# A change to a kernel

A Trainium2 kernel in raw Bass. Each change is traced through the code before it is run; then its result is given, and at the end why.

## The inputs

From the reference program:

~~~python
D_MODEL = 1024
BATCH = 1
SEQ = 128
DEPTH = 4
DEC_BATCH = 1
DEC_SEQ = 256
PAST_LEN = 128
GRID_W = 64
N_MIXERS = 4
N_LAYERS_POOL = (DEPTH + 3) // 4
N_LAYERS_SSD = (DEPTH + 2) // 4
N_LAYERS_CONV = (DEPTH + 1) // 4
N_LAYERS_ATTN = DEPTH // 4
N_MOD = 6
EPS = 1e-6
POOL_WINDOWS = (2, 4, 8, 16)
POOL_GROUP = D_MODEL // len(POOL_WINDOWS)
SSD_D_INNER = 2 * D_MODEL
SSD_HEAD_DIM = 64
SSD_HEADS = SSD_D_INNER // SSD_HEAD_DIM
SSD_GROUPS = 8
SSD_STATE = 128
SSD_CONV = 3
SSD_CHUNK = 128
SSD_GN = SSD_GROUPS * SSD_STATE
SSD_CONV_DIM = SSD_D_INNER + 2 * SSD_GN
SSD_IN_DIM = SSD_D_INNER + SSD_CONV_DIM + 2 * SSD_HEADS
CONF_KERNEL = 31
ATTN_HEADS = 8
ATTN_KV_HEADS = 2
ATTN_HEAD_DIM = 128
ROPE_THETA = 10000.0
Q_BLOCK = 128
FFN_DIM = 2816
FFN_CONV = 3
kernel_name = 'hybrid_diffusion_prefix_trunk_step'
~~~

The reference program's inputs, by name, type and shape:

~~~text
x_prompt: float32 [1, 128, 1024]
x_sample: float32 [1, 256, 1024]
state_ssd: float32 [1, 1, 2, 32, 64, 128]
cache_k: float32 [1, 1, 128, 2, 128]
cache_v: float32 [1, 1, 128, 2, 128]
c: float32 [1, 1024]
c_ctx: float32 [1024]
w_mod: float32 [4, 1024, 6144]
b_mod: float32 [4, 6144]
norm_g: float32 [4, 4, 1024]
pool_w: float32 [1, 4, 256, 256]
pool_scale: float32 [1, 1024]
ssd_w_in: float32 [1, 1024, 6208]
ssd_conv_w: float32 [1, 3, 4096]
ssd_conv_b: float32 [1, 4096]
ssd_dt_bias: float32 [1, 2, 32]
ssd_a_log: float32 [1, 2, 32]
ssd_d: float32 [1, 2, 32]
ssd_norm_g: float32 [1, 2048]
ssd_w_out: float32 [1, 2048, 1024]
conf_w_in: float32 [1, 1024, 2048]
conf_b_in: float32 [1, 2048]
conf_dw: float32 [1, 31, 1024]
conf_dw_b: float32 [1, 1024]
conf_ln_g: float32 [1, 1024]
conf_ln_b: float32 [1, 1024]
conf_w_out: float32 [1, 1024, 1024]
conf_b_out: float32 [1, 1024]
attn_w_qkv: float32 [1, 1024, 1536]
attn_q_g: float32 [1, 128]
attn_k_g: float32 [1, 128]
attn_w_o: float32 [1, 1024, 1024]
ffn_w_in: float32 [4, 1024, 5632]
ffn_dw: float32 [4, 3, 5632]
ffn_dw_b: float32 [4, 5632]
ffn_w_out: float32 [4, 2816, 1024]
~~~

## The kernel

This version passes the check below. Parts that the changes do not touch are left out, as marked.

~~~python
from contextlib import ExitStack
import numpy as np
import concourse.bass as bass
from concourse import mybir
F32 = mybir.dt.float32
F32R = mybir.dt.float32r
BF16 = mybir.dt.bfloat16
ALU = mybir.AluOpType
ACT = mybir.ActivationFunctionType
AX = mybir.AxisListType
P = 128
D = 1024
KD = D // P
CTX, LAT = 128, 256
LAT0 = CTX + 1
COLS = CTX + 1 + LAT + 1
AT = [0, LAT0, LAT0 + P]
# ... lines 18 to 28 left out
SSD_HEADS, HEAD = 32, 64
GROUPS, STATE = 8, 128
HPG = SSD_HEADS // GROUPS
GW = HPG * HEAD
# ... lines 33 to 40 stand in the diff
DT_LEAST = 1e-37
TAPS31 = 31
REACH = TAPS31 // 2
CGAP = REACH + CTX + REACH + 1 + LAT + REACH
CGAP_AT = [REACH, 2 * REACH + 1 + CTX]
CONVOLVED = CGAP - TAPS31 + 1
CONV_DVE = 3
CONV_PE = KD - CONV_DVE
QUARTER = 4
LANES = P // QUARTER
TAP_GROUPS = -(-TAPS31 // QUARTER)
SHIFTED = CONVOLVED + QUARTER * (TAP_GROUPS - 1)
# ... lines 53 to 58 stand in the diff
C_TAPS = CONV_DVE * TAPS31
C_BIN = C_TAPS + CONV_PE * QUARTER * TAP_GROUPS
C_DWB, C_LNG, C_LNB, C_ALL = (C_BIN + k * KD for k in (2, 3, 4, 5))
AH, AKV, AD = 8, 2, 128
REP = AH // AKV
PAST = 128
# ... lines 65 to 88 left out
def plan():
# ... lines 90 to 101 left out
    for s in order:
# ... lines 103 to 106 left out
        for _ in range(s.chunks):
            owner.append(s)
            dve += not s.name.startswith("conf")
            dve_at.append(dve)
    return {s.name: s for s in order}, order, owner, dve_at
def mod_plan():
    total = 6 * DEPTH
    phases = [list(range(START_VECTORS))]
    while phases[-1][-1] + 1 < total:
        first = phases[-1][-1] + 1
        phases.append(list(range(first, min(first + END_VECTORS, total))))
    slot, uses, before, last, count = [], [], [], {}, {}
    for n, vectors in enumerate(phases):
        for i in range(MOD_PIECES * len(vectors)):
            s = i % (MOD_SLOTS if n else START_SLOTS)
            count[s] = count.get(s, 0) + 1
            slot.append(s)
            uses.append(count[s])
            before.append(last.get(s))
            last[s] = len(slot) - 1
    return phases, slot, uses, before
def build_trunk(nc, a, out):
# ... lines 129 to 131 left out
    with ExitStack() as ctx:
        def sb(name, shape, dt=F32, stack=ctx):
            return stack.enter_context(nc.sbuf_tensor(name, shape, dt))
        def sem(name):
# ... lines 136 to 141 stand in the diff
        raw = sb("raw", [P, SLOTS, WIDE])
        w_hi = sb("w_hi", [P, SLOTS, WIDE], F32R)
        w_lo = sb("w_lo", [P, SLOTS, WIDE], F32R)
        mod_raw = sb("mod_raw", [P, 2, 2 * D])
        gb = sb("gb", [P, 2, D])
        rowc = sb("rowc", [P, D])
        with ExitStack() as part:
# ... lines 149 to 172 left out
        with ExitStack() as part:
# ... lines 174 to 177 left out
        with ExitStack() as part:
# ... lines 179 to 182 left out
        with ExitStack() as part:
            mod_base = sb("mod_base", [P, MOD_SLOTS - 2, 2 * D], F32, part)
        with ExitStack() as part:
            sb("g_under", [P, KF, 2, COLS], F32, part)
            mod_acc = sb("mod_acc", [P, 2 * D], F32, part)
        with ExitStack() as part:
            sb("mod_row0_under", [P, len(WINDOWS), POOL_W], F32, part)
            mod_row0 = sb("mod_row0", [P, 2, 2 * D], F32, part)
        with ExitStack() as part:
            mod_y = []
            for i, count in enumerate((2, 3, 2)):
                with ExitStack() as under:
# ... lines 195 to 197 left out
        with ExitStack() as part:
            zt = sb("zt", [P, KI, COLS], F32, part)
            xbc = sb("xbc", [P, CONV_TILES, COLS], F32, part)
            state0 = sb("state0", [P, 2, 2, GW], F32, part)
# ... lines 202 to 205 left out
        with ExitStack() as part:
# ... lines 207 to 209 left out
        with ExitStack() as part:
            conf_tab = sb("conf_tab", [P, C_ALL], F32, part)
# ... lines 212 to 215 left out
            tap_diag = sb("tap_diag", [P, CONV_PE, QUARTER, TAP_GROUPS, LANES], F32, part)
            glu = sb("glu", [P, KD, GLU_W], F32, part)
            convolved = sb("convolved", [P, KD, CONVOLVED], F32, part)
        with ExitStack() as part:
# ... lines 220 to 234 left out
        glu_dram = nc.dram_tensor("glu_dram", [CONV_PE, P, GLU_W], F32, kind="Internal").ap()
        rows_dram = nc.dram_tensor("rows_dram", [2 + 2 * DEPTH, 16 * P], F32, kind="Internal").ap()
        g_hi, g_lo = g[:, :, 0, :], g[:, :, 1, :]
        flat_mod = mod_raw[:, :, :].rearrange("p s n -> p (s n)")
        flat_gb = gb[:, :, :].rearrange("p s n -> p (s n)")
        flat_wk = wk[:, :, :].rearrange("p s n -> p (s n)")
        flat_stage = stage[:, :, :, :].rearrange("p s k n -> p (s k n)")
# ... lines 242 to 257 stand in the diff
        ln_sq = flat_wk[:, 0:4 * CONVOLVED].rearrange("p (s n) -> p s n", s=4)
        ln_std = flat_stage[:, 0:CONVOLVED]
        ln_inv = flat_stage[:, 512:512 + CONVOLVED]
        pair = [ctx.enter_context(nc.psum_tensor(f"pair{i}", [P, 1024], F32)) for i in range(4)]
        def bank(i):
            return pair[i // 2][:, i % 2 * 512:(i % 2 + 1) * 512]
# ... lines 264 to 326 left out
        s_copied = sem("s_copied")
        s_cum = sem("s_cum")
        s_cexp = sem("s_cexp")
        s_seg = sem("s_seg")
        s_sum = sem("s_sum")
        s_rows = sem("s_rows")
        s_exp = sem("s_exp")
        s_w = sem("s_w")
# ... lines 335 to 338 left out
        s_y = sem("s_y")
# ... lines 340 to 348 left out
        ssd_std_ready = sem("ssd_std_ready")
        ssd_inv_ready = sem("ssd_inv_ready")
        conf_loaded = sem("conf_loaded")
# ... lines 352 to 357 stand in the diff
        pe_conv = sem("pe_conv")
        ln_sum = sem("ln_sum")
        ln_centred = sem("ln_centred")
# ... lines 361 to 399 left out
            return s.width if s.name.startswith("conf") else s.width // 2
        def event(t, c):
# ... lines 402 to 407 stand in the diff
        def last_unit(e):
            return e < event(2 * DEPTH - 1, 0)
# ... lines 410 to 422 left out
        def seg_bank(u, d):
            return bank((2, 3, 7)[(2 * u + d) % 3])
        def latent_step(v):
            return 3 * (v // 2) + 1 + v % 2
# ... lines 427 to 461 left out
        def _(sp):
# ... lines 463 to 478 left out
            def load_gate(t):
# ... lines 480 to 482 left out
                sp.dma_start(gb[:, :, :].rearrange("p s n -> p (s n)"),
                             rows_dram[2 + t:3 + t, :].broadcast_to([P, 2 * D])).then_inc(gb_loaded, 16)
# ... lines 485 to 491 left out
            sp.dma_start(rowc[:, :], a["pool_scale"].broadcast_to([P, D])).then_inc(loaded0, 16)
# ... lines 493 to 498 left out
            for r in range(2):
                sp.wait_ge(row_stored[r], 16)
                sp.dma_start(row0[:, r, :, :].rearrange("p s n -> p (s n)"),
                             rows_dram[r:r + 1, :].broadcast_to([P, 2 * D])).then_inc(row0_loaded, 16)
# ... lines 503 to 518 left out
            def scan_traffic():
                for g in range(GROUPS):
                    if g >= 2:
                        sp.wait_ge(s_y, 3 * (g - 2) + 3)
# ... lines 523 to 528 left out
                    if g >= 1:
                        sp.wait_ge(s_taken, 3 * (g - 1) + 1)
                        sp.dma_start(out["state"][:, :, (g - 1) * GW:g * GW], state_new).then_inc(state_stored, 16)
                sp.wait_ge(s_taken, 3 * (GROUPS - 1) + 1)
                sp.dma_start(out["state"][:, :, (GROUPS - 1) * GW:], state_new).then_inc(state_stored, 16)
# ... lines 534 to 537 left out
            for n, s in enumerate(order[1:], 1):
# ... lines 539 to 576 left out
                elif s.name == "conf_in":
                    load_to(s.n0 + 10)
                    load_gate(4)
                    sp.dma_start(rowc[:, :], a["conf_out_b"].broadcast_to([P, D])).then_inc(rowc_loaded, 16)
                    load_ends(4, 0, 1)
                    for k in range(CONV_PE):
# ... lines 583 to 620 left out
        def _(pool):
# ... lines 622 to 630 left out
            def unit_low(t, c):
                e, cols = event(t, c), slice(AT[c], AT[c] + P)
# ... lines 633 to 655 left out
            def scan_pool():
                for g, c, u, v in steps():
                    pool.wait_ge(s_copied, u + 1)
                    xt = turned[u % SCAN_SLOTS][:, P:P + GW].rearrange("p (h q) -> p h q", h=HPG)
                    if u:
                        pool.wait_ge(s_state, u)
                    for d in state_dirs(c):
                        h0 = d * SSD_HEADS + g * HPG
                        ins = pool.tensor_tensor(x_end[:, d, :].rearrange("p (h q) -> p h q", h=HPG), xt,
                                                 to_end[:, c, h0:h0 + HPG].unsqueeze(2).broadcast_to([P, HPG, HEAD]),
                                                 ALU.mult)
                    ins.then_inc(s_xend, 1)
# ... lines 668 to 674 stand in the diff
            def ssd_end():
                n0 = lin["ssd_out"].n0
                for m in range(KI):
                    low_to(n0 + SLOTS + max(0, m - 6) // 2)
                    pool.wait_ge(y_sq_ready, m + 1)
                    if m == 1:
                        pool.wait_ge(state_stored, 16 * GROUPS)
                        pool.tensor_tensor(ssd_sum, ssd_sq[:, 0, :], ssd_sq[:, 1, :], ALU.add).then_inc(y_sq_added, 1)
                    elif m:
                        pool.wait_ge(y_sq_added, m - 1)
                        pool.tensor_tensor(ssd_sum, ssd_sum, ssd_sq[:, m % 4, :], ALU.add).then_inc(y_sq_added, 1)
                low_to(n0 + KI)
            def conf_pool():
# ... lines 688 to 691 left out
                for k, (_, w, _) in enumerate(STREAMS):
                    pool.memset(glu[:, :, end:CGAP_AT[k]], 0.0)
                    end = CGAP_AT[k] + w
                pool.memset(glu[:, :, end:], 0.0).then_inc(glu_ready, 1)
                for m in range(KD):
                    low_to(n0 + 2 * m + 5)
                    pool.wait_ge(evac, EVAC_CONF + 2 * m + 2)
                    for c0, w, k in STREAMS:
                        pool.tensor_tensor(glu[:, m, CGAP_AT[k]:CGAP_AT[k] + w], linear_half[:, m % HALF_SLOTS, c0:c0 + w],
                                           gate_half[:, m % HALF_SLOTS, c0:c0 + w], ALU.mult).then_inc(glu_ready, 1)
                    low_to(n0 + 2 * m + 6)
            def rope_pool():
                n0 = lin["qk"].n0
                pool.wait_ge(attn_loaded, 32)
                for i, t in enumerate(QK_ORDER):
                    low_to(n0 + i + 5)
                    pool.wait_ge(qk_normed, i + 1)
                    to = q_turned[:, t, :] if t < AH else k_all[:, t - AH, PAST:]
                    pool.tensor_tensor(to, qkv[:, t, LAT0:LAT0 + LAT], attn_tab[:, A_COS:A_COS + LAT],
# ... lines 711 to 732 left out
        def _(act):
            done = [0]
            def round_to(n):
                while done[0] < min(n, chunks):
# ... lines 737 to 741 left out
                    act.activation(w_hi[:, m % SLOTS, 0:w], raw[:, m % SLOTS, 0:w], ACT.Copy).then_inc(w_rounded, 1)
# ... lines 743 to 782 left out
            def unit_high(t, c):
                e, cols = event(t, c), slice(AT[c], AT[c] + P)
                act.wait_ge(stage_act, e + 1)
                act.wait_ge(stage_dve, e + 1)
                act.activation(h_hi[:, :, cols], stage[:, e % 2, :, :], ACT.Copy).then_inc(h_hi_ready, 1)
# ... lines 788 to 803 left out
            def copy_row(r):
# ... lines 805 to 807 left out
                act.activation(grow[:, r % 2, :], ROW_BANK[0:16, 0:P], ACT.Copy).then_inc(row_copied, 1)
# ... lines 809 to 811 left out
            def ffn_in(l):
                s = lin[f"ffn_in{l}"]
                p0 = l * PAIRS
                for j in range(FFN_TILES):
                    c, pr = s.conv0 + j, j // 2
                    if j % 2 == 0 and j:
                        act.wait_ge(gate_ready, p0 + pr)
                        act.activation(g_hi[:, pr - 1, :], gate[:, (pr - 1) % 2, :], ACT.Copy).then_inc(g_hi_ready, 1)
# ... lines 820 to 829 left out
                act.activation(g_hi[:, PAIRS - 1, :], gate[:, (PAIRS - 1) % 2, :], ACT.Copy).then_inc(g_hi_ready, 1)
# ... lines 831 to 849 left out
            def dt_prepare():
                act.activation(rowc[:, 960:1024], dt_rows[:, 1, :], ACT.Exp).then_inc(dt_act, 1)
                act.wait_ge(w_used, lin["ssd_dt"].n0 + 1)
                act.activation(dt_columns, bank(7)[0:NDT, 0:COLS], ACT.Copy).then_inc(evac, 1)
# ... lines 854 to 856 left out
                act.activation(rowc[:, 576:768], rowc[:, 384:576], ACT.Exp, scale=-1.0).then_inc(dt_act, 1)
                for m in range(1, KI):
# ... lines 859 to 862 left out
                    if m == 6:
                        act.wait_ge(z_dt, DT_DVE - 1)
                        act.activation(to_end, to_end, ACT.Exp).then_inc(dt_act, 1)
                        act.activation(full_decay, full_decay, ACT.Exp).then_inc(dt_act, 1)
                        act.wait_ge(dt_pe, 3)
                        act.activation(cum_rows[:, :, :], bank(4)[:, 0:3 * P].rearrange("p (c i) -> p c i", c=3),
                                       ACT.Copy).then_inc(dt_act, 1)
# ... lines 870 to 885 stand in the diff
                            ins = act.activation(to[:, hs], seg_bank(u, d)[:, hs], ACT.Exp, bias=shift[:, c, col:col + 1])
                        ins.then_inc(s_exp, 1)
# ... lines 888 to 901 left out
            def conf_mix():
                s = lin["conf_in"]
                act.wait_ge(conf_loaded, 16)
                def conv_evac(k):
                    m = CONV_DVE + k
                    act.wait_ge(pe_tap, k + 1)
                    act.activation(convolved[:, m, :], bank(4 + k % 2)[:, 0:CONVOLVED], ACT.Identity,
                                   bias=conf_tab[:, C_DWB + m:C_DWB + m + 1]).then_inc(pe_conv, 1)
# ... lines 910 to 915 stand in the diff
                        conv_evac(done_conv)
                        done_conv += 1
# ... lines 918 to 921 left out
                    act.activation((linear_half, gate_half)[gated][:, tile % HALF_SLOTS, :], tile_bank(m)[:, 0:COLS],
                                   ACT.Sigmoid if gated else ACT.Identity, bias=conf_tab[:, C_BIN + m:C_BIN + m + 1]
                                   ).then_inc(evac, 1)
                    if m == 3:
                        copy_row(6)
# ... lines 927 to 935 stand in the diff
                        act.wait_ge(ln_sq_sum, m - 3)
                    act.activation(ln_sq[:, m % 4, :], convolved[:, m, :], ACT.Square).then_inc(ln_sq_ready, 1)
                act.wait_ge(ln_sq_sum, KD)
                act.activation(ln_std, bank(7)[:, 0:CONVOLVED], ACT.Sqrt, scale=1.0 / D,
                               bias=eps_col[:, 0:1]).then_inc(ln_std_ready, 1)
                for m in range(KD + 1):
                    if m < KD:
                        act.wait_ge(ln_scaled, m + 1)
                        act.activation(convolved[:, m, :], convolved[:, m, :], ACT.Silu,
                                       scale=conf_tab[:, C_LNG + m:C_LNG + m + 1],
                                       bias=conf_tab[:, C_LNB + m:C_LNB + m + 1]).then_inc(mid_ready, 1)
                    if m:
                        act.wait_ge(mid_ready, m)
                        for c0, w, k in STREAMS:
                            ins = act.activation(h_hi[:, m - 1, c0:c0 + w],
                                                 convolved[:, m - 1, CONVOLVED_AT[k]:CONVOLVED_AT[k] + w], ACT.Copy)
                        ins.then_inc(mid_hi, 1)
            def qk_mix():
                s = lin["qk"]
                for i in range(QK + 1):
                    if i < QK:
                        t = QK_ORDER[i]
                        act.wait_ge(w_used, s.n0 + i + 1)
                        act.activation(qkv[:, t, :], tile_bank(i)[:, 0:COLS], ACT.Copy)
# ... lines 960 to 972 left out
                for c in range(3):
# ... lines 974 to 977 left out
                    act.activation(v_rows[:, c, :], bank(c)[:, 0:AKV * AD], ACT.Copy).then_inc(v_copied, 1)
                round_to(lin["attn_out"].n0 + SLOTS)
            def attn_act():
                for u in range(3 * AH + 3):
                    if u < 3 * AH:
# ... lines 983 to 987 left out
                        act.activation(prob[:, u % 2, 0:w], bank(u % 2)[:, 0:w], ACT.Exp, scale=SCALE,
                                       bias=neg_max[:, u % 2:u % 2 + 1], accum_out=row_sum[:, u % 2:u % 2 + 1]
                                       ).then_inc(att_exp, 1)
                    if 2 <= u < 3 * AH + 2:
# ... lines 992 to 996 left out
                        act.activation(prob_t[:, b % 2, 0:w], bank(2 + b % 2)[:, 0:w], ACT.Copy).then_inc(att_pt, 1)
                    if u >= 3:
# ... lines 999 to 1001 left out
                        act.activation(h_hi[:, h, AT[c]:AT[c] + P], bank(4 + b % 2)[:, 0:P], ACT.Copy).then_inc(att_hi, 1)
# ... lines 1003 to 1014 left out
            for k in range(KD):
                act.wait_ge(pooled, k + 1)
                act.activation(h_hi[:, k, :], bank(6 + k % 2)[:, 0:COLS], ACT.Copy).then_inc(pooled_hi, 1)
            transition(0, lin["ffn_in0"].n0)
            for l in range(DEPTH):
# ... lines 1020 to 1038 left out
                if l + 1 < DEPTH:
                    transition(2 * l + 1, lin[["ssd_conv", "conf_in", "qk"][l]].n0)
                    if l == 1:
                        act.wait_ge(mod_used, end_pieces(3)[-1] + 1)
                        act.dma_start(conf_tab[:, :], a["conf_tab"]).then_inc(conf_loaded, 16)
# ... lines 1044 to 1051 left out
        def _(vec):
# ... lines 1053 to 1065 left out
            def mod_vector(i):
# ... lines 1067 to 1073 left out
                vec.tensor_tensor(modc[:, l % 2, v, :, :], mod_turned[:, i % 2, :, 0:2].rearrange("p t s -> p s t"),
                                  b_mod[:, l, v, :].unsqueeze(1).broadcast_to([P, 2, KD]), ALU.add).then_inc(mod_done, 1)
            def coefficient(l, part):
# ... lines 1077 to 1079 left out
                if part % 2 == 0:
                    vec.scalar_tensor_tensor(out=coef[:, l % 2, part, :, :], in0=modc[:, l % 2, v, :, :], scalar=1.0,
                                             in1=gain, op0=ALU.add, op1=ALU.mult).then_inc(coef_ready, 1)
# ... lines 1083 to 1100 left out
            def weigh(t, c):
                e, s = event(t, c), STREAM[c]
                to = wk[:, e % 2, :]
# ... lines 1104 to 1108 left out
                if t in (0, 4):
                    if t == 4:
                        vec.wait_ge(rowc_loaded, 16)
                    vec.tensor_tensor(to, src, rowc[:, :], ALU.add if t else ALU.mult).then_inc(pre_ready, 1)
# ... lines 1113 to 1115 left out
                vec.tensor_tensor(to, src, gb[:, s, :], ALU.mult).then_inc(weighed, 1)
            def residual(t, c):
# ... lines 1118 to 1123 left out
                vec.scalar_tensor_tensor(out=x[:, c, :], in0=wk[:, e % 2, :], scalar=inv[:, i:i + 1], in1=x[:, c, :],
                                         op0=ALU.mult, op1=ALU.add).then_inc(x_ready, 1)
# ... lines 1126 to 1168 left out
            def ffn_in(l):
                s = lin[f"ffn_in{l}"]
                p0 = l * PAIRS
                for j in range(FFN_TILES):
# ... lines 1173 to 1175 left out
                    vec.scalar_tensor_tensor(out=acc[:, j % 4, 1:COLS], in0=b[:, 0:COLS - 1], scalar=taps[:, l, j, 0:1],
                                             in1=acc[:, j % 4, 1:COLS], op0=ALU.mult, op1=ALU.add).then_inc(tap_first, 1)
# ... lines 1178 to 1182 left out
                    vec.scalar_tensor_tensor(out=acc[:, j % 4, 0:COLS - 1], in0=b[:, 1:COLS], scalar=taps[:, l, j, 2:3],
                                             in1=acc[:, j % 4, 0:COLS - 1], op0=ALU.mult, op1=ALU.add).then_inc(conv_done, 1)
# ... lines 1185 to 1193 left out
            def ssd_conv():
                s = lin["ssd_conv"]
                for j in range(CONV_TILES):
# ... lines 1197 to 1199 left out
                    vec.scalar_tensor_tensor(out=xbc[:, j, 1:COLS], in0=b[:, 0:COLS - 1], scalar=ssd_taps[:, j, 0:1],
                                             in1=xbc[:, j, 1:COLS], op0=ALU.mult, op1=ALU.add).then_inc(tap_first, 1)
                    vec.wait_ge(tap_first, c + 1)
                    vec.scalar_tensor_tensor(out=xbc[:, j, 0:COLS - 1], in0=b[:, 1:COLS], scalar=ssd_taps[:, j, 2:3],
                                             in1=xbc[:, j, 0:COLS - 1], op0=ALU.mult, op1=ALU.add).then_inc(conv_done, 1)
                    low_to(s.n0 + j + 5)
                low_to(lin["ssd_z"].n0 + 4)
            def dt_prepare():
# ... lines 1208 to 1212 left out
                r, v, mag, e, q = (rowc[:, j * 192:(j + 1) * 192] for j in range(5))
                v3 = v.rearrange("p (c h) -> p c h", c=3)
                vec.wait_ge(dt_pe, 1)
                link(vec.tensor_tensor(v3, bank(6)[:, 0:192].rearrange("p (c h) -> p c h", c=3),
                                       dt_rows[:, 0, :].unsqueeze(1).broadcast_to([P, 3, NDT]), ALU.add))
# ... lines 1218 to 1220 left out
                link(vec.tensor_scalar(r, e, 2.0, None, ALU.add))
# ... lines 1222 to 1225 left out
                for k in (13, 11, 9, 7, 5, 3):
                    link(vec.scalar_tensor_tensor(out=q, in0=q, scalar=1.0 / k, in1=mag, op0=ALU.add, op1=ALU.mult))
                link(vec.scalar_tensor_tensor(out=q, in0=q, scalar=1.0, in1=r, op0=ALU.add, op1=ALU.mult))
                link(vec.tensor_scalar(v, v, 0.0, None, ALU.max))
                flat_dt = dtv[:, :, :].rearrange("p c h -> p (c h)")
                link(vec.scalar_tensor_tensor(out=flat_dt, in0=q, scalar=2.0, in1=v, op0=ALU.mult, op1=ALU.add))
                link(vec.scalar_tensor_tensor(out=adt, in0=rowc[:, 960:1024].unsqueeze(1).broadcast_to([P, 3, NDT]),
# ... lines 1233 to 1236 left out
                ch.did(vec.tensor_tensor(head_row[:, :].rearrange("p (d h) -> p d h", d=2), halves[:, :, 0, :],
                                         halves[:, :, 1, :], ALU.add))
# ... lines 1239 to 1246 left out
                ch.did(vec.scalar_tensor_tensor(out=shift[:, :, :], in0=cum, scalar=-1.0,
                                                in1=log_dt.rearrange("p (c h) -> p c h", c=3), op0=ALU.mult, op1=ALU.add))
# ... lines 1249 to 1259 left out
            def scan_dve():
                skip = ssd_cols[:, 0, :]
                ch.did(vec.tensor_tensor(skip, skip, ssd_cols[:, 1, :], ALU.add))
                ch.wait()
                def output(g, c, u):
                    vec.wait_ge(s_y, u + 1)
                    c0 = AT[c]
                    for t in range(2):
                        k = 2 * g + t
                        ins = vec.scalar_tensor_tensor(
                            out=xbc[:, k, c0:c0 + P], in0=xbc[:, k, c0:c0 + P], scalar=skip[:, k:k + 1],
                            in1=bank(4 + u % 2)[:, t * P:(t + 1) * P], op0=ALU.mult, op1=ALU.add)
# ... lines 1272 to 1275 left out
                def take_state(g, c, u):
# ... lines 1277 to 1280 left out
                        vec.tensor_copy(state_new, bank(6).rearrange("p (d n) -> p d n", d=2)).then_inc(s_taken, 1)
                        return
                    d = c - 1
# ... lines 1284 to 1312 stand in the diff
                take_state(*ALL_STEPS[-1][:3])
                for step in ALL_STEPS[-SCAN_LAG:]:
                    output(*step[:3])
            def ssd_end():
                n0 = lin["ssd_out"].n0
                vec.wait_ge(s_out, 3 * GROUPS)
                vec.wait_ge(s_y, 3 * GROUPS)
# ... lines 1320 to 1333 left out
            def conf_mix():
                vec.wait_ge(conf_loaded, 16)
                ch.did(vec.tensor_tensor(ident4[:, :], ident[:, 0:LANES], ident[:, LANES:2 * LANES], ALU.add))
                for q in range(2, QUARTER):
                    ch.wait()
                    ch.did(vec.tensor_tensor(ident4[:, :], ident4[:, :], ident[:, q * LANES:(q + 1) * LANES], ALU.add))
                ch.wait()
                for k in range(CONV_PE):
                    at = C_TAPS + k * QUARTER * TAP_GROUPS
                    width = QUARTER * TAP_GROUPS
                    vec.tensor_tensor(tap_diag[:, k, :, :, :].rearrange("p q t c -> p (q t) c"),
                                      ident4[:, :].unsqueeze(1).broadcast_to([P, width, LANES]),
                                      conf_tab[:, at:at + width].unsqueeze(2).broadcast_to([P, width, LANES]),
                                      ALU.mult).then_inc(diag_ready, 1)
                low_to(lin["conf_in"].n0 + 2 * KD + SLOTS)
                for group in CONV_GROUPS:
                    size = len(group)
# ... lines 1351 to 1365 stand in the diff
                                             in1=convolved[:, m, :], op0=ALU.mult, op1=ALU.add).then_inc(ln_centred, 1)
                vec.wait_ge(ln_std_ready, 1)
                vec.reciprocal(ln_inv, ln_std).then_inc(ln_inv_ready, 1)
# ... lines 1369 to 1371 left out
                for m in range(KD + 2):
                    if m < KD:
                        vec.tensor_tensor(convolved[:, m, :], convolved[:, m, :], ln_inv, ALU.mult).then_inc(ln_scaled, 1)
                    if m >= 2:
                        t = m - 2
                        vec.wait_ge(mid_hi, t + 1)
                        for c0, w, k in STREAMS:
                            ins = vec.tensor_tensor(h_lo[:, t, c0:c0 + w],
                                                    convolved[:, t, CONVOLVED_AT[k]:CONVOLVED_AT[k] + w],
# ... lines 1381 to 1383 left out
            def qk_mix():
                n0 = lin["qk"].n0
                vec.wait_ge(attn_loaded, 32)
                def rotate(i):
# ... lines 1388 to 1393 left out
                    to = q_turned[:, t, :] if t < AH else k_all[:, t - AH, PAST:]
                    vec.wait_ge(qk_cos, i + 1)
                    vec.wait_ge(qk_sin, i + 1)
                    vec.tensor_tensor(to, to, rot_sin[:, i % 2, :], ALU.add).then_inc(qk_turned, 1)
# ... lines 1398 to 1411 left out
            def attn_dve():
                def o_low(b):
                    h, c = b // 3, b % 3
                    vec.wait_ge(att_hi, b + 1)
                    cols = slice(AT[c], AT[c] + P)
# ... lines 1417 to 1458 left out
            for c in range(3):
# ... lines 1460 to 1462 left out
                vec.tensor_tensor(h_rows[:, c, :], h_rows[:, c, :], row0[:, 1, STREAM[c], :], ALU.add).then_inc(rows_ready, 1)
# ... lines 1464 to 1497 left out
        def _(ten):
# ... lines 1499 to 1501 left out
            def mod_piece(p):
# ... lines 1503 to 1507 left out
                to = mod_bank(i)
# ... lines 1509 to 1558 left out
            def out_part(hi, lo, k, n, c, first, last):
                cols = slice(AT[c], AT[c] + P)
                for half in range(2):
                    to = bank(2 * c + half)
# ... lines 1563 to 1565 left out
                    ins = ten.matmul(to, hi[:, k, cols], wl, start=False, stop=last)
# ... lines 1567 to 1620 left out
            def dt_prepare():
# ... lines 1622 to 1626 left out
                for c in range(3):
                    ins = ten.transpose(bank(6)[:, c * NDT:(c + 1) * NDT], dt_columns[:, AT[c]:AT[c] + P],
# ... lines 1629 to 1633 left out
                for d in range(2):
                    hs = slice(d * SSD_HEADS, (d + 1) * SSD_HEADS)
                    ten.matmul(cum[:, :, hs], tri[:, d, :], adt[:, :, hs], start=True, stop=True, skip_group_check=True)
                ten.matmul(bank(5)[:, 192:384], ones[:, :], adt.rearrange("p c h -> p (c h)"),
                           start=True, stop=True, skip_group_check=True).then_inc(dt_pe, 1)
                for c in range(3):
                    for d in range(2):
                        hs = slice(d * SSD_HEADS, (d + 1) * SSD_HEADS)
                        for rows in range(2 * d, 2 * d + 2):
                            ins = ten.matmul(bank(4)[rows * SSD_HEADS:(rows + 1) * SSD_HEADS, c * P:(c + 1) * P],
                                             adt[:, c, hs], tri[:, d, :], start=True, stop=True, skip_group_check=True)
# ... lines 1645 to 1647 left out
            def scan_pe():
                def output(g, c, u, v, heads):
                    if heads[0] == 0:
                        if u >= 2:
                            ten.wait_ge(s_out, u - 1)
                        ten.wait_ge(s_w, u + 1)
                        ten.wait_ge(s_copied, u + 1)
# ... lines 1655 to 1659 left out
                    for h in heads:
                        o = b[HEAD * (h % 2):HEAD * (h % 2 + 1), h // 2 * P:(h // 2 + 1) * P]
                        hs, ws = slice(h * HEAD, (h + 1) * HEAD), slice(h * P, (h + 1) * P)
# ... lines 1663 to 1670 stand in the diff
                        ins.then_inc(s_y, 1)
                def outside_of(u, d):
                    ten.matmul(seg_bank(u, d), ident_r[:, :], outside[:, d, :].unsqueeze(1).broadcast_to([P, HPG, P]),
                               start=False, stop=True, skip_group_check=True).then_inc(s_seg, 1)
                def states(c, u):
                    ten.wait_ge(s_copied, u + 1)
# ... lines 1677 to 1679 left out
                    for d in state_dirs(c):
                        ins = ten.matmul(bank(6)[:, d * GW:(d + 1) * GW], turned[u % SCAN_SLOTS][:, 0:P], x_end[:, d, :],
                                         start=True, stop=True, skip_group_check=True)
                    ins.then_inc(s_state, 1)
                ten.wait_ge(xbc_ready, CONV_TILES)
                ten.wait_ge(s_rows, 2)
                for g, c, u, v in steps():
# ... lines 1687 to 1692 stand in the diff
                    for t in range(2):
                        ten.transpose(b[:, (t + 1) * P:(t + 2) * P], xbc[:, 2 * g + t, cols], ident[:, :])
                    ten.matmul(b[:, 3 * P:], xbc[:, KI + g, cols], xbc[:, KI + GROUPS + g, cols],
                               start=True, stop=True).then_inc(s_turned, 1)
                    if u:
                        states((u - 1) % 3, u - 1)
# ... lines 1699 to 1705 stand in the diff
                                             cum_rows[:, c, :], start=h == 0, stop=False, skip_group_check=True)
                        ins.then_inc(s_cum, 1)
                        if not c:
                            outside_of(u, d)
                    for d in range(2):
                        if u >= SCAN_LAG:
                            output(*ALL_STEPS[u - SCAN_LAG], range(2 * d, 2 * d + 2))
                        if c:
                            ten.wait_ge(s_cexp, 2 * v + d + 1)
                            outside_of(u, d)
                states(2, 3 * GROUPS - 1)
                for step in ALL_STEPS[-SCAN_LAG:]:
                    output(*step, range(HPG))
            def ssd():
# ... lines 1720 to 1728 left out
                def ready(k):
                    ten.wait_ge(y_lo_ready, k + 1)
                    if k == KI - TAIL:
                        ten.wait_ge(y_sq_added, KI - 1)
                        for c in range(3):
                            ins = ten.matmul(bank(6)[:, c:c + 1], ssd_sum[:, AT[c]:AT[c] + P], ones[:, 0:1], start=True,
                                             stop=True, skip_group_check=True)
                        ins.then_inc(y_sum, 1)
                def free(c):
                    ten.wait_ge(s_out, 3 * GROUPS)
                    ten.wait_ge(s_taken, 3 * GROUPS)
                    ten.wait_ge(s_w, 3 * GROUPS)
                out_product(sums, 2, y_hi, y_lo, ready, free)
            def conf():
                s = lin["conf_in"]
                in_start(3)
                def conv(k):
# ... lines 1746 to 1750 left out
                    for t in range(TAP_GROUPS):
                        for q in range(QUARTER):
                            ins = ten.matmul(b[q * LANES:(q + 1) * LANES, 0:CONVOLVED], tap_diag[:, k, q, t, :],
                                             shifted[:, k % SHIFT_SLOTS, q, QUARTER * t:QUARTER * t + CONVOLVED],
                                             start=t == 0, stop=t == TAP_GROUPS - 1, skip_group_check=True)
                    ins.then_inc(pe_tap, 1)
                def mean_part(m, first, last):
# ... lines 1758 to 1764 stand in the diff
                    if j >= 4:
                        ten.wait_ge(evac, EVAC_CONF + j - 3)
                    in_tile(s, j, 3)
                    if conv_behind(j) is not None:
                        conv(conv_behind(j))
# ... lines 1770 to 1775 stand in the diff
                    ins = mean_part(m, False, m == CONV_DVE - 1)
                ins.then_inc(ln_sum, 1)
                for m in range(KD):
                    ten.wait_ge(ln_sq_ready, m + 1)
                    ten.matmul(bank(7)[:, 0:CONVOLVED], ones[:, :], ln_sq[:, m % 4, :], start=m == 0, stop=m == KD - 1
# ... lines 1781 to 1783 left out
                def free(c):
                    ten.wait_ge(pe_conv, CONV_PE)
                    ten.wait_ge(evac, EVAC_CONF + 2 * KD)
                out_product(lin["conf_out"], 4, h_hi, h_lo, ready, free)
            def attn():
# ... lines 1789 to 1817 left out
                for c in range(3):
                    cols = slice(AT[c], AT[c] + P)
# ... lines 1820 to 1877 left out
            def pool_mix():
# ... lines 1879 to 1904 left out
                for c in range(3):
# ... lines 1906 to 1910 left out
                    for g in range(4):
                        to = pair[c][:, g * 256:(g + 1) * 256]
# ... lines 1913 to 2034 left out
~~~

## The check

Each version is built for the chip and then run in the instruction-level simulator with its race detector on. The run must end, and the outputs must be finite and agree with the reference within bounds. A version can fail by a data race, a semaphore race, a deadlock, NaN or inf, wrong values, a read of memory that it has not written, or a refusal by the build. The simulator fills memory that was never written with NaN and refuses most reads of bytes that still belong to an earlier tile.

## Change 1, to the kernel above

~~~diff
--- before.py
+++ after.py
@@ -33,8 +33,9 @@
 KI = INNER // P
 CONV_TILES = KI + 2 * GROUPS
 NDT = 2 * SSD_HEADS
-SCAN_LAG = 2
+SCAN_LAG = 3
 SCAN_SLOTS = SCAN_LAG + 1
+C_SLOTS = 3
 DT_ADT = 18
 DT_DVE = DT_ADT + 3
 FAR = 2.0 ** 100
@@ -53,6 +54,7 @@
 GLU_W = SHIFTED + QUARTER
 SHIFT_SLOTS = 3
 CONV_BEHIND = 7
+TAPS_OUT_BEHIND = 13
 CONV_GROUPS = [(0, 1), (2,)]
 HALF_SLOTS = 3
 CONVOLVED_AT = [at - REACH for at in CGAP_AT]
@@ -136,6 +138,8 @@
             return ctx.enter_context(nc.semaphore(name))
         x = sb("x", [P, 3, D])
         h_hi = sb("h_hi", [P, KD, COLS], F32R)
+        with ExitStack() as part:
+            state1 = sb("state1", [P, 2, 2, GW], F32, part)
         h_lo = sb("h_lo", [P, KD, COLS], F32R)
         wk = sb("wk", [P, 2, D])
         stage = sb("stage", [P, 2, KD, P])
@@ -242,16 +246,15 @@
         def by_dir(ap):
             return ap.rearrange("p (d n) -> p d n", d=2)
         decay = [flat_mod[:, k * 512:(k + 1) * 512] for k in range(SCAN_SLOTS)]
-        decay_back = [flat_mod[:, 1536 + k * 512:2048 + k * 512] for k in range(2)]
-        c_scaled = [by_dir(flat_mod[:, 3072:4096]), by_dir(flat_gb[:, 1024:2048])]
-        turned = [flat_gb[:, 0:512], flat_gb[:, 512:1024], flat_wk[:, 0:512]]
+        one_way = [[flat_mod[:, 2048 + d * 1024 + k * 512:2560 + d * 1024 + k * 512] for d in range(2)] for k in range(2)]
+        c_scaled = [by_dir(flat_gb[:, 1024:2048]), by_dir(flat_wk[:, 512:1536]), by_dir(rowc[:, :])]
+        turned = [flat_gb[:, 0:512], flat_gb[:, 512:1024], flat_wk[:, 0:512], flat_stage[:, 1408:1920]]
         adt = flat_wk[:, 512:704].rearrange("p (c h) -> p c h", c=3)
         log_dt = flat_wk[:, 704:896]
         x_end = by_dir(flat_wk[:, 1536:2048])
         state_new = by_dir(flat_stage[:, 0:512])
         to_end = flat_stage[:, 512:704].rearrange("p (c h) -> p c h", c=3)
         full_decay = flat_stage[:, 704:896].rearrange("p (c h) -> p c h", c=3)
-        state1 = by_dir(flat_stage[:, 896:1408])
         dt_columns = flat_stage[0:NDT, 1408:1408 + COLS]
         ssd_sq = flat_wk[:, 0:4 * COLS].rearrange("p (s n) -> p s n", s=4)
         ssd_sum = flat_stage[:, 0:COLS]
@@ -352,6 +355,7 @@
         glu_ready = sem("glu_ready")
         conf_tap = sem("conf_tap")
         shift_loaded = [sem(f"shift_loaded{i}") for i in range(SHIFT_SLOTS)]
+        tap_copied = sem("tap_copied")
         glu_stored = [sem(f"glu_stored{i}") for i in range(SHIFT_SLOTS)]
         diag_ready = sem("diag_ready")
         pe_tap = sem("pe_tap")
@@ -402,6 +406,8 @@
             return 3 * t + c
         def squares(t, c, which):
             return 3 + (2 * event(t, c) + which if t < 2 * DEPTH - 1 else 2 * event(t, 0) + c)
+        def tap_bank(m):
+            return bank((7, 6)[m % 2])[:, 0:CONVOLVED]
         def conv_behind(j):
             k = (j - CONV_BEHIND) // 2 - CONV_DVE
             return k if j % 2 and 0 <= k < CONV_PE else None
@@ -668,7 +674,7 @@
                     if c:
                         for d in range(2):
                             pool.wait_ge(s_cexp, 2 * v + d + 1)
-                            cs = c_scaled[v % 2][:, d, :].rearrange("p (h i) -> p h i", h=HPG)
+                            cs = c_scaled[v % C_SLOTS][:, d, :].rearrange("p (h i) -> p h i", h=HPG)
                             c0 = AT[c]
                             pool.tensor_tensor(cs, cs, xbc[:, KI + GROUPS + g, c0:c0 + P].unsqueeze(1).broadcast_to(
                                 [P, HPG, P]), ALU.mult).then_inc(s_cs, 1)
@@ -870,16 +876,16 @@
             def scan_act():
                 for g, c, u, v in steps():
                     if c:
-                        if v >= 2:
-                            act.wait_ge(s_y, latent_step(v - 2) + 1)
+                        if v >= C_SLOTS:
+                            act.wait_ge(s_y, latent_step(v - C_SLOTS) + 1)
                         for d in range(2):
                             act.wait_ge(s_cum, 2 * u + d + 1)
-                            act.activation(c_scaled[v % 2][:, d, :], seg_bank(u, d), ACT.Exp).then_inc(s_cexp, 1)
+                            act.activation(c_scaled[v % C_SLOTS][:, d, :], seg_bank(u, d), ACT.Exp).then_inc(s_cexp, 1)
                     for d in range(2):
                         act.wait_ge(s_seg, 2 * u + d + 1)
-                        if d and u >= 2:
+                        if u >= 2:
                             act.wait_ge(s_sum, u - 1)
-                        to = decay_back[u % 2] if d else seg_bank(u, 0)
+                        to = one_way[u % 2][d]
                         for h in range(HPG):
                             hs = slice(h * P, (h + 1) * P)
                             col = d * SSD_HEADS + g * HPG + h
@@ -910,6 +916,9 @@
                 def glu_store(k):
                     act.wait_ge(glu_ready, 1 + 2 * (CONV_DVE + k) + 2)
                     act.dma_start(glu_dram[k], glu[:, CONV_DVE + k, :]).then_inc(glu_stored[k % SHIFT_SLOTS], 16)
+                def taps_out(m):
+                    act.wait_ge(conf_tap, TAPS31 * max(g[-1] + 1 for g in CONV_GROUPS if m in g))
+                    act.activation(convolved[:, m, :], tap_bank(m), ACT.Copy).then_inc(tap_copied, 1)
                 done_conv = 0
                 for m in range(2 * KD):
                     if m and conv_behind(m - 1) is not None:
@@ -927,9 +936,14 @@
                     round_to(s.n0 + m + 5)
                     if gated and tile > CONV_DVE:
                         glu_store(tile - CONV_DVE - 1)
+                    if m == TAPS_OUT_BEHIND:
+                        taps_out(0)
+                        taps_out(1)
                 glu_store(CONV_PE - 1)
-                for k in range(done_conv, CONV_PE):
+                for k in range(done_conv, CONV_PE - 1):
                     conv_evac(k)
+                taps_out(2)
+                conv_evac(CONV_PE - 1)
                 for m in range(KD):
                     act.wait_ge(ln_centred, m + 1)
                     if m >= 4:
@@ -1284,29 +1298,28 @@
                     h0 = d * SSD_HEADS + g * HPG
                     if c == 1:
                         vec.wait_ge(state_loaded[g % 2], 16 * (g // 2 + 1))
-                    if g:
-                        vec.wait_ge(s_y, 3 * g)
+                    if g >= 2:
+                        vec.wait_ge(s_y, 3 * (g - 1))
                     n = ch.did(vec.tensor_tensor(
-                        state1[:, d, :].rearrange("p (h q) -> p h q", h=HPG),
+                        state1[:, g % 2, d, :].rearrange("p (h q) -> p h q", h=HPG),
                         state0[:, g % 2, d, :].rearrange("p (h q) -> p h q", h=HPG),
                         full_decay[:, c, h0:h0 + HPG].unsqueeze(2).broadcast_to([P, HPG, HEAD]), ALU.mult))
                     ch.wait(n)
-                    vec.tensor_tensor(state1[:, d, :], state1[:, d, :], bank(6)[:, d * GW:(d + 1) * GW],
+                    vec.tensor_tensor(state1[:, g % 2, d, :], state1[:, g % 2, d, :], bank(6)[:, d * GW:(d + 1) * GW],
                                       ALU.add).then_inc(s_taken, 1)
                 for g, c, u, v in steps():
                     vec.wait_ge(s_turned, u + 1)
                     if u >= SCAN_SLOTS:
                         vec.wait_ge(s_y, u - SCAN_SLOTS + 1)
-                    vec.tensor_copy(turned[u % SCAN_SLOTS], bank(u % 2)).then_inc(s_copied, 1)
+                    vec.tensor_copy(turned[u % SCAN_SLOTS][:, 0:P + GW], bank(u % 2)[:, 0:P + GW]).then_inc(s_copied, 1)
                     if u:
                         take_state(*ALL_STEPS[u - 1][:3])
                     vec.wait_ge(s_exp, 2 * u + 2)
-                    vec.tensor_tensor(seg_bank(u, 0), seg_bank(u, 0), decay_back[u % 2], ALU.add).then_inc(s_sum, 1)
+                    to = decay[u % SCAN_SLOTS]
+                    vec.tensor_tensor(to, one_way[u % 2][0], one_way[u % 2][1], ALU.add).then_inc(s_sum, 1)
                     vec.wait_ge(s_sum, u + 1)
-                    vec.wait_ge(s_copied, u + 1)
-                    vec.tensor_tensor(decay[u % SCAN_SLOTS].rearrange("p (h i) -> p h i", h=HPG),
-                                      seg_bank(u, 0).rearrange("p (h i) -> p h i", h=HPG),
-                                      turned[u % SCAN_SLOTS][:, P + GW:].unsqueeze(1).broadcast_to([P, HPG, P]),
+                    w = to.rearrange("p (h i) -> p h i", h=HPG)
+                    vec.tensor_tensor(w, w, bank(u % 2)[:, P + GW:].unsqueeze(1).broadcast_to([P, HPG, P]),
                                       ALU.mult).then_inc(s_w, 1)
                     if u >= SCAN_LAG:
                         output(*ALL_STEPS[u - SCAN_LAG][:3])
@@ -1351,15 +1364,17 @@
                     base = group[0] * TAPS31
                     for m in group:
                         vec.wait_ge(glu_ready, 1 + 2 * m + 2)
-                        vec.tensor_scalar(convolved[:, m, :], glu[:, m, 0:CONVOLVED], conf_tab[:, m * TAPS31:m * TAPS31 + 1],
+                        if m >= 2:
+                            vec.wait_ge(tap_copied, m - 1)
+                        vec.tensor_scalar(tap_bank(m), glu[:, m, 0:CONVOLVED], conf_tab[:, m * TAPS31:m * TAPS31 + 1],
                                           conf_tab[:, C_DWB + m:C_DWB + m + 1], ALU.mult, ALU.add).then_inc(conf_tap, 1)
                     for k in range(1, TAPS31):
                         for m in group:
                             vec.wait_ge(conf_tap, base + size * (k - 1) + m - group[0] + 1)
                             vec.scalar_tensor_tensor(
-                                out=convolved[:, m, :], in0=glu[:, m, k:k + CONVOLVED],
+                                out=tap_bank(m), in0=glu[:, m, k:k + CONVOLVED],
                                 scalar=conf_tab[:, m * TAPS31 + k:m * TAPS31 + k + 1],
-                                in1=convolved[:, m, :], op0=ALU.mult, op1=ALU.add).then_inc(conf_tap, 1)
+                                in1=tap_bank(m), op0=ALU.mult, op1=ALU.add).then_inc(conf_tap, 1)
                 vec.wait_ge(ln_sum, 1)
                 for m in range(KD):
                     vec.scalar_tensor_tensor(out=convolved[:, m, :], in0=bank(6)[:, 0:CONVOLVED], scalar=-1.0 / D,
@@ -1663,8 +1678,8 @@
                         terms = [(turned[u % SCAN_SLOTS][:, P + h * HEAD:P + (h + 1) * HEAD], decay[u % SCAN_SLOTS][:, ws])]
                         if c:
                             for d in range(2):
-                                st = state0[:, g % 2, d, hs] if d == c - 1 else state1[:, d, hs]
-                                terms.append((st, c_scaled[v % 2][:, d, ws]))
+                                st = state0[:, g % 2, d, hs] if d == c - 1 else state1[:, g % 2, d, hs]
+                                terms.append((st, c_scaled[v % C_SLOTS][:, d, ws]))
                         for n, (lhs, rhs) in enumerate(terms):
                             ins = ten.matmul(o, lhs, rhs, start=n == 0, stop=n == len(terms) - 1)
                     if heads[-1] == HPG - 1:
@@ -1687,6 +1702,7 @@
                     c0 = AT[c]
                     if u >= 2:
                         ten.wait_ge(s_copied, u - 1)
+                        ten.wait_ge(s_w, u - 1)
                     b = bank(u % 2)
                     cols = slice(c0, c0 + P)
                     ten.transpose(b[:, 0:P], xbc[:, KI + g, cols], ident[:, :])
@@ -1699,7 +1715,7 @@
                     for d in range(2):
                         i = 2 * u + d - 3
                         if i >= 0:
-                            ten.wait_ge(s_exp if i % 2 else s_w, i + 1 if i % 2 else i // 2 + 1)
+                            ten.wait_ge(s_exp, i + 1)
                         for h in range(HPG):
                             col = d * SSD_HEADS + g * HPG + h
                             ins = ten.matmul(seg_bank(u, d)[:, h * P:(h + 1) * P], head_row[:, col:col + 1].broadcast_to([P, P]),
@@ -1758,7 +1774,7 @@
                     if m >= CONV_DVE:
                         ten.wait_ge(pe_conv, m - CONV_DVE + 1)
                     else:
-                        ten.wait_ge(conf_tap, TAPS31 * max(g[-1] + 1 for g in CONV_GROUPS if m in g))
+                        ten.wait_ge(tap_copied, m + 1)
                     return ten.matmul(bank(6)[:, 0:CONVOLVED], ones[:, :], convolved[:, m, :], start=first, stop=last)
                 convolved_tiles = 0
                 for j in range(2 * KD):
@@ -1770,6 +1786,7 @@
                         convolved_tiles += 1
                 for k in range(convolved_tiles, CONV_PE):
                     conv(k)
+                ten.wait_ge(tap_copied, 2)
                 for m in range(CONV_DVE, KD):
                     mean_part(m, m == CONV_DVE, False)
                 for m in range(CONV_DVE):
~~~

### Trace

1. Hunks in order.
- Constants: SCAN_LAG 2→3, so SCAN_SLOTS is 4; C_SLOTS = 3; TAPS_OUT_BEHIND = 13.
- `state1` becomes a [P,2,2,256] tensor laid under `h_lo`.
- Views: `decay` gets 4 slots; `one_way` replaces `decay_back`; `c_scaled` gets 3 slots (gb, wk, rowc); `turned` gets a fourth in stage; the old `state1` view goes.
- New semaphore `tap_copied`; `tap_bank(m)` gives bank 7, 6, 7.
- Pool and ACT scan: index v % C_SLOTS, a wait on `s_y`, both exps to `one_way`, `s_sum` for both d.
- ACT conf: `taps_out` copies the tap banks to `convolved`.
- DVE scan: `state1` double slot, partial `turned` copy, sum and product in `decay`.
- DVE conf: taps accumulate in PSUM.
- PE: operands, wait on `s_w`, seg wait on `s_exp` only, means wait on `tap_copied`.

2. Do the views overlap? flat_mod is 4096 wide. decay takes 0..2047. one_way (d,k) starts at 2048, 2560 (d=0) and 3072, 3584 (d=1), ending at 4096. In wk, turned[2] is 0:512, c_scaled[1] is 512:1536, x_end 1536:2048. In stage: state_new 0:512, to_end and full_decay to 896, turned[3] 1408:1920 of 2048. gb: 0:512, 512:1024, 1024:2048. rowc is 1024. All are disjoint.

3. Are the old owners finished? c_scaled[1] covers adt and log_dt; it is first written at v=1, u=2, after `s_cum` from PE, whose queue has the adt matmuls earlier. PE reached u=2 through `ten.wait_ge(s_copied, u - 1)`, a DVE increment after DVE's dt work, so log_dt and the rowc temporaries are behind it too. rowc's first write is at v=2, u=4. turned[3] covers dt_columns at u=3, after `s_turned`, which follows the PE transposes of dt_columns. Later, `ssd_end` waits `s_y` at 24 on DVE, and SP's rowc reload sits in the conf_in branch. Some of the later gates are in left-out lines.

4. state1 under h_lo is 4096 bytes against 8*386*4 = 12352, so there is no growth. ACT evacuates z tiles up to KI-1 in `dt_prepare`, before the scan. DVE's state1 write follows states from PE, later in its queue than the products that read h_lo. The exact `s_state` wait is in left-out lines; the sum reads bank 6, which already needed it. h_lo is next written in the transition after ssd_out.

5. Slot reuse on DVE: at u=4, `vec.wait_ge(s_y, u - SCAN_SLOTS + 1)` asks 1, meaning output 0 is complete. That frees turned[0] and decay[0]. At u=12 it asks 9, output 8. At u=23 it asks 20, output 19. The states read of turned at step u-4 stands earlier in PE order than that output. Closed.

6. one_way: ACT at u=2 waits `s_sum` ≥ 1, DVE's read of step 0, for both d. DVE waits `s_exp` 2u+2 before its sum. The product rereads `to` after `vec.wait_ge(s_sum, u + 1)`, so the same-engine read-after-write has its semaphore. The product has one PSUM operand, bank(u%2)[:,384:], and writes SBUF, which is legal under the Trainium skill's PSUM page.

7. The new late read of bank(u%2): could PE overwrite it at u+2? PE now has `ten.wait_ge(s_w, u - 1)`; at u=2 it asks 1, the product of step 0. The removed `s_copied` wait is not needed, since `s_turned` u+1 covers the PSUM source. The shortened copy leaves turned[:,384:512] unwritten; printed readers use 0:128 and 128:384 only.

8. Seg banks: index 2u+d rotates over (2,3,7). At u=2, d=0, i=1 and PE waits `s_exp` 2, which is event 1. DVE no longer touches these banks. The cexp read precedes the exp of the same event on ACT, so it is covered.

9. c_scaled: v=3 is u=5 and asks `s_y` ≥ latent_step(0)+1 = 2. PE issues output 1 at step 4. v=4 (u=7) asks 3, output 2, issued at step 5. v=5 (u=8) asks 5, output 4, issued at step 7. v=15 (u=23) asks for v=12, u=19, issued at step 22. Every request is issued at least one step before, so no cycle. Pool indexes with the same C_SLOTS, as does PE.

10. state1 slot g%2: group g=2 waits `s_y` ≥ 3, the outputs 0..2 of group 0, which used slot 0; g=7 waits 18, outputs 15..17 of group 5. At DVE step 3g+2 the needed output 3g-4 was issued at PE step 3g-1. Output (g,1) needs the c=2 state, taken at DVE step u+2, and is issued at u+3. SP's load of group g needs `s_y` 3(g-1), again PE step 3g-1, before the DVE step 3g+1 which wants the previous state_new stored. No cycle. PE and DVE tails both cover ALL_STEPS[-3:].

11. The output bank: output 3 is issued at step 6 and waits `s_out` 2, output 1 on DVE at step 4. In the tail, output 23 waits 22, output 21, which DVE runs after take_state. Closed.

12. Conf taps: group (0,1) uses banks 7 and 6, 62 increments. `taps_out(0)` and `(1)` wait 62. Tile 2 goes to bank 7 and waits `tap_copied` ≥ 1, the copy of tile 0. Its increments go 63..93, and `taps_out(2)` waits 93. The DVE writes are fp32, with one PSUM input. Each tap waits for its predecessor's increment.

13. Does ACT stall for ever at m=13? It waits for 62 taps, which need glu tiles 0 and 1, from evac of m≤3. DVE needs nothing later. At the end ACT evacuates convs to k=3, copies tile 2 and then evacuates conv 4. PE issues all convs before waiting `tap_copied` 2. No cycle.

14. Banks 6 and 7 afterwards: the mean goes to bank 6 after `ten.wait_ge(tap_copied, 2)`, so tile 1 is copied. Square sums in bank 7 need ln_centred, thus ln_sum, thus all three copies. DVE's rewrite of `convolved` also follows ln_sum.

15. Banks 6 and 7 before and during: tile evacuation rotates over four banks, conv has 4 and 5. DVE's first tap needs glu_ready 3, thus evac of tile 1, after the transition's PE work. `copy_row(6)` at m == 3 reads ROW_BANK while taps may run. If that were bank 6 or 7 it would collide, as the PSUM page warns. Its definition and its PE writer are left out, so nothing printed shows a clash.

16. Nothing printed fails. The riskiest new access is the tap accumulation in banks 6 and 7 beside unseen row traffic. In the scan it is the product's read of bank(u%2), closed by `ten.wait_ge(s_w, u - 1)`. The forecast is a pass, with a data race as the main remaining risk.

Verdict before the run: it passes the check (chance of passing: 73 in 100).

### Result

The version read memory that it had not written, or went out of bounds.

~~~text
RuntimeError: Attempt to read data for sbuf tensor h_lo (id: 9) accessed memory that's potentially conflicting with
  - state1 (line 136, 
~~~

## Trying a fix

The message, cut after `line 136,`, names `h_lo` (id 9) as the tensor read and `state1` as the conflict; 136 belongs to `state1`. `state1 = sb("state1", [P, 2, 2, GW], F32, part)` put 1024 words under the start of `h_lo`, whose rows hold 386. The transition rewrites only `AT[c]:AT[c] + P`, so columns 128 and 385 keep their earlier contents, likely zeros set once. The scan overwrites words 128, 385, 514, 771 and 900, and a later full-width read of `h_lo`, likely in a linear, meets them. Step 4 checked size and order, not these columns. A repair needs 1024 words without lasting contents. Copies into `turned` now use 384 of 512 words; packing them leaves room in stage and gb. No other printed new view shows this slip.

~~~diff
--- before.py
+++ after.py
@@ -139,6 +139,4 @@
         x = sb("x", [P, 3, D])
         h_hi = sb("h_hi", [P, KD, COLS], F32R)
-        with ExitStack() as part:
-            state1 = sb("state1", [P, 2, 2, GW], F32, part)
         h_lo = sb("h_lo", [P, KD, COLS], F32R)
         wk = sb("wk", [P, 2, D])
@@ -249,5 +247,6 @@
         one_way = [[flat_mod[:, 2048 + d * 1024 + k * 512:2560 + d * 1024 + k * 512] for d in range(2)] for k in range(2)]
         c_scaled = [by_dir(flat_gb[:, 1024:2048]), by_dir(flat_wk[:, 512:1536]), by_dir(rowc[:, :])]
-        turned = [flat_gb[:, 0:512], flat_gb[:, 512:1024], flat_wk[:, 0:512], flat_stage[:, 1408:1920]]
+        turned = [flat_gb[:, 0:384], flat_gb[:, 384:768], flat_wk[:, 0:384], flat_stage[:, 1664:2048]]
+        state1 = [[flat_stage[:, 896:1152], flat_stage[:, 1152:1408]], [flat_stage[:, 1408:1664], flat_gb[:, 768:1024]]]
         adt = flat_wk[:, 512:704].rearrange("p (c h) -> p c h", c=3)
         log_dt = flat_wk[:, 704:896]
@@ -1302,9 +1301,9 @@
                         vec.wait_ge(s_y, 3 * (g - 1))
                     n = ch.did(vec.tensor_tensor(
-                        state1[:, g % 2, d, :].rearrange("p (h q) -> p h q", h=HPG),
+                        state1[g % 2][d].rearrange("p (h q) -> p h q", h=HPG),
                         state0[:, g % 2, d, :].rearrange("p (h q) -> p h q", h=HPG),
                         full_decay[:, c, h0:h0 + HPG].unsqueeze(2).broadcast_to([P, HPG, HEAD]), ALU.mult))
                     ch.wait(n)
-                    vec.tensor_tensor(state1[:, g % 2, d, :], state1[:, g % 2, d, :], bank(6)[:, d * GW:(d + 1) * GW],
+                    vec.tensor_tensor(state1[g % 2][d], state1[g % 2][d], bank(6)[:, d * GW:(d + 1) * GW],
                                       ALU.add).then_inc(s_taken, 1)
                 for g, c, u, v in steps():
@@ -1679,5 +1678,5 @@
                         if c:
                             for d in range(2):
-                                st = state0[:, g % 2, d, hs] if d == c - 1 else state1[:, g % 2, d, hs]
+                                st = state0[:, g % 2, d, hs] if d == c - 1 else state1[g % 2][d][:, hs]
                                 terms.append((st, c_scaled[v % C_SLOTS][:, d, ws]))
                         for n, (lhs, rhs) in enumerate(terms):
~~~

Nothing of the scan now writes under `h_lo`, so its gap columns survive. Stage is packed as 896:1408, 1408:1664 and 1664:2048; gb as 0:384, 384:768, 768:1024 and 1024:2048, without overlap or new allocation. `dt_columns` is dead before either view over it is written, and outputs through 23 already keep gb and stage busy. The remaining risks are a left-out full-width use of `turned`, a left-out release gate, and a clash of the taps with row traffic in bank 6 or 7. Chance of passing: 71 in 100.

The patched version passed the check.

The run confirms that moving `state1` off `h_lo` removes the refusal, and that the packed stage and gb views raise no other fault in this check; the patched version was not run on a chip. The patch cures the fault and adds no wait. It gives up only the placement under `h_lo`; the double slot stays. That the separators hold zeros, and which read met them, remain guesses at left-out lines, marked as likely. The write to `h_lo` in the transition is left out too: that it misses columns 128 and 385 is inferred from the printed slice of `unit_low`.

## Why change 1 failed

The deciding rule comes from the check and its message: for most reads, the bytes that a tensor reads must not still belong to another one. Scratch under a persisting tensor is safe only where every borrowed byte that a later read of that tensor takes in is rewritten before that read. Before the change, `state1` lay in `flat_stage[:, 896:1408]`, away from `h_lo`.

A chip would likely be harmed too (not run): the tap lines read neighbours through `b[:, 0:COLS - 1]` and `b[:, 1:COLS]`, so the separator must give padding at the context's end and the latent's start. State values left there would leak in.

The trace in hindsight. Step 4 went wrong. It closed on "h_lo is next written in the transition after ssd_out", as if that write reached every byte covered, and never asked which columns are written.

The printed `LAT0 = CTX + 1`, `COLS = CTX + 1 + LAT + 1` and `AT = [0, LAT0, LAT0 + P]` leave the separators outside every unit. `unit_low` carries the same slice, and evacuations read `0:COLS`. Mapping the flat words of `state1` onto rows of `COLS` would have shown five borrowed words that these slices miss. Step 16 then wrote "Nothing printed fails" and ranked the PSUM taps and `bank(u%2)` as riskiest. It passed over the new alias, and its forecast of a pass was wrong.

The recounted numbers of steps 5 and 8 to 12 hold: `s_y` 1, 9 and 20; latent waits 2, 3, 5 and 20; `conf_tap` 62 and 93. The possible `copy_row(6)` clash in step 15 was not shown by the patched version, which keeps those lines.

To carry over. When scratch is laid under a tensor that persists, map its flat words onto that tensor's rows and check that each borrowed column that a later read takes in, separators included, is rewritten before that read. A byte total that fits, and a later partial write, do not settle it.
